# A change to a kernel

A Trainium2 kernel in raw Bass. Each change is traced through the code before it is run; then its result is given, and at the end why.

## The inputs

From the reference program:

~~~python
D_MODEL = 1024
BATCH = 1
SEQ = 256
DEPTH = 2
HEAD_DIM = 64
CONV_CH = 512
CONV_K = 3
FOX_HEADS = 8
FOX_WIDTH = FOX_HEADS * HEAD_DIM
EVEN_IN = 3 * CONV_CH + 3 * FOX_WIDTH + FOX_HEADS
Q_BLOCK = 128
NSA_GROUPS = 4
NSA_HPG = 4
NSA_HEADS = NSA_GROUPS * NSA_HPG
NSA_WIDTH = NSA_HEADS * HEAD_DIM
NSA_KV = NSA_GROUPS * HEAD_DIM
CMP_LEN = 32
CMP_STRIDE = 16
SLC_LEN = 64
SLC_TOPN = 16
WINDOW = 512
SLC_QCHUNK = 16
ODD_IN = NSA_WIDTH + 6 * NSA_KV + 3 * NSA_HEADS
REL_BUCKETS = 32
REL_MAX_DIST = 128
PEER_HEADS = 8
PEER_NKEYS = 128
PEER_EXPERTS = PEER_NKEYS * PEER_NKEYS
PEER_QDIM = 128
PEER_TOPK = 16
PEER_CHUNK = 128
N_EVEN = (DEPTH + 1) // 2
N_ODD = DEPTH // 2
EPS = 1e-6
NEG_INF = -1e30
FORCE_SCORE = 1e6
N_HEADS = D_MODEL // HEAD_DIM
SWA_Q_HEADS = N_HEADS // 2
SWA_KV_HEADS = max(1, SWA_Q_HEADS // 4)
MOBA_HEADS = N_HEADS - SWA_Q_HEADS
SWA_WIDTH = SWA_Q_HEADS * HEAD_DIM
SWA_KV_WIDTH = SWA_KV_HEADS * HEAD_DIM
MOBA_WIDTH = MOBA_HEADS * HEAD_DIM
def setup_inputs(seed=0):
    out = dict(first_inputs(seed))
    for name, value in second_inputs(seed + 1).items():
        if name != "x":
            out[name + "_2"] = value
    return out
def setup_inputs(seed=0):
    import zlib
    import numpy as np
    out = dict(_drawn_inputs(seed))
    spreads = {}
    factors = {'ada_b': 3.166,
     'even_q_g': 8.0,
     'even_k_g': 8.0,
     'odd_b_gate': 48.79,
     'odd_q_g': 8.0,
     'odd_k_g': 8.0,
     'odd_cmp_pos': 4.393,
     'ada_b_2': 2.764,
     'mix_b_in_2': 5.7,
     'attn_sinks_2': 4.736,
     'group_gain_2': 8.207,
     'rel_table': 4.234}
    for name, (base, spread) in spreads.items():
        noise = np.random.default_rng([zlib.crc32(name.encode()), seed]).standard_normal(out[name].shape)
        drawn = base * np.exp(spread * noise) if base else spread * noise
        out[name] = jnp.asarray(drawn.astype(out[name].dtype))
    for name, factor in factors.items():
        out[name] = (out[name] * factor).astype(out[name].dtype)
    return out
~~~

## The kernel

This version passes the check below. Parts that the changes do not touch are left out, as marked.

~~~python
import math
from contextlib import ExitStack
import numpy as np
import concourse.bass as bass
from concourse import mybir
F32 = mybir.dt.float32
F32R = mybir.dt.float32r
U32 = mybir.dt.uint32
ALU = mybir.AluOpType
ACT = mybir.ActivationFunctionType
AX = mybir.AxisListType
P = 128
S = 256
TT = S // P
D = 1024
KD = D // P
# ... lines 17 to 46 left out
NVEC = 30
# ... lines 48 to 74 left out
PHASES = ["mix0", "peer0", "mix1", "peer1", "ffn0", "hyb0", "ffn1", "ffn2", "hyb1", "ffn3"]
_SIZE = {"mix0": MIX0_UNITS, "mix1": MIX1_UNITS, "peer": PEER_UNITS, "ffn": FFN_UNITS, "hyb": HYB_UNITS}
def phase_units(name):
    return _SIZE[name] if name in _SIZE else _SIZE[name[:-1]]
def program(nc, xT, par, tab, vrow, cond, ada, stream, out):
    phases = PHASES
    start = {}
    units = 0
    for ph in phases:
# ... lines 84 to 89 left out
    split0, nsplit = {}, 0
    for ph in PHASES:
        split0[ph] = nsplit
        nsplit += {"p": 2 * NE - NPLAIN, "f": 3 * NF, "h": HYB_SPLIT, "m": 0}[ph[0]]
    xhi0, xlo0 = {}, {}
    xhis = xlos = 0
    for ph in PHASES:
        xhi0[ph], xlo0[ph] = xhis, xlos
# ... lines 98 to 101 left out
    for ph in PHASES[4:]:
        norm_no[ph] = k
        k += 2
    with ExitStack() as ctx:
# ... lines 106 to 117 left out
        ps = [ctx.enter_context(nc.psum_tensor(f"ps{i}", [P, 512], F32)) for i in range(8)]
        x = sb("x", [P, KD, S])
        hT = sb("hT", [P, KD, S])
        ring = sb("ring", [P, SLOTS, UNIT])
        mods = sb("mods", [P, NVEC, KD])
        prm = sb("prm", [P, NPAR])
        stat = sb("stat", [P, 2, S])
        acol = sb("acol", [P, KD])
# ... lines 126 to 204 left out
        cond_late = hT[:].rearrange("p a b -> p (a b)")[:, 0:D]
# ... lines 206 to 234 left out
        xlo = over("expert_x_low", "hT", [P, KD, S])
# ... lines 236 to 245 left out
        pq = stat
        xt = x[:].rearrange("p a b -> p (a b)").rearrange("p (t d) -> p t d", t=TT)
# ... lines 248 to 259 left out
        unit_done = sem("unit_done")
        setup_done = sem("setup_done")
        first_done = sem("first_done")
# ... lines 263 to 279 left out
        h_ready = sem("h_ready")
# ... lines 281 to 327 left out
        hx_ready = sem("hx_ready")
        hx_read = sem("hx_read")
# ... lines 330 to 366 left out
        xlo_ready = sem("xlo_ready")
# ... lines 368 to 378 left out
        def late_phase(ph):
            return PHASES.index(ph) >= 4
        def row_no(ph):
            return PHASES.index(ph) - 3
        def row_of(ph):
            return arow[:, 1 if ph.startswith("hyb") else 0, :]
        def row_arrived(ph):
            if ph.startswith("hyb"):
                return hyb_row_ready, 16 * (int(ph[-1]) + 1)
            return row_ready, 16 * (1 if ph == "peer1" else int(ph[-1]) + 2)
# ... lines 389 to 395 stand in the diff
            i = PHASES.index(ph) + 1
            return PHASES[i] if i < len(PHASES) and PHASES[i].startswith("hyb") else None
        def next_ffn(ph):
            i = phases.index(ph) + 1
            return phases[i] if i < len(phases) and phases[i].startswith("ffn") else None
        def cmp_cols(tt):
            o = (1 - tt) * P + CMP_LEN - 1
# ... lines 403 to 419 left out
        def wait_unit(pe, unit, it=0, per=0):
# ... lines 421 to 426 left out
        def parts_of(unit, n):
            if n in (split0["ffn0"] - 2, split0["ffn0"] - 1):
                return late[:, n % 2, :], low_of(unit)
            if n in (split0["ffn1"] + 2, split0["ffn2"] + 2, split0["ffn3"] + 2):
                return spare[:], low_of(unit)
            extra = late if n >= split0["ffn0"] else early
            four = n >= split0["ffn0"] or any(0 <= n - split0[ph] < DIRECT - NPLAIN for ph in ("peer0", "peer1"))
            return (extra if four and n % 4 >= 2 else whi)[:, n % 2, :], low_of(unit)
        def wait_used(eng, unit, it=0, per=0):
            eng.wait_ge(unit_done, it * per + unit + 1)
# ... lines 437 to 441 left out
        def _(sp):
# ... lines 443 to 454 left out
            with sp.Fori(1, rounds) as i:
                for s in range(SLOTS):
                    sp.wait_ge(unit_done, i * SLOTS + (s - SLOTS + 1))
                    sp.dma_start(ring[:, s], stream[i * SLOTS + s]).then_inc(loaded[s], 16)
            for u in range(rounds * SLOTS, first_late):
                sp.wait_ge(unit_done, u - SLOTS + 1)
                sp.dma_start(ring[:, u % SLOTS], stream[u]).then_inc(loaded[u % SLOTS], 16)
            rounds = (units - first_late) // LATE_SLOTS
            for k in range(min(LATE_SLOTS, units - first_late)):
                if k >= SLOTS:
                    sp.wait_ge(unit_done, first_late + k - LATE_SLOTS + 1)
                sp.dma_start(raw_of(first_late + k), stream[first_late + k]).then_inc(loaded_late[k], 16)
            if rounds > 1:
                with sp.Fori(1, rounds) as i:
                    for k in range(LATE_SLOTS):
                        sp.wait_ge(unit_done, i * LATE_SLOTS + (first_late + k - LATE_SLOTS + 1))
                        sp.dma_start(raw_of(first_late + k), stream[i * LATE_SLOTS + (first_late + k)]).then_inc(loaded_late[k], 16)
            for u in range(first_late + rounds * LATE_SLOTS, units):
                sp.wait_ge(unit_done, u - LATE_SLOTS + 1)
                sp.dma_start(raw_of(u), stream[u]).then_inc(loaded_late[(u - first_late) % LATE_SLOTS], 16)
            for tt in range(TT):
                sp.wait_ge(x_ready, KD * (len(phases) - 1) + 4 * (tt + 1))
                sp.dma_start(out[tt * P:(tt + 1) * P, :], xt[:, tt, :]).then_inc(out_done, 16)
# ... lines 478 to 484 stand in the diff
                    if h_from is not None:
                        pe.wait_ge(h_ready, h_from + kt + 1)
# ... lines 487 to 492 stand in the diff
                pe.wait_ge(wlo_ready, it * per + (n + 1))
                for kt in range(KD):
                    if x_from is not None and kt % 2 == 0:
                        pe.wait_ge(xlo_ready, x_from + kt // 2 + 1)
                    pe.matmul(out, hi[:, kt, :], xh[:, kt, :], start=(kt == 0), stop=False)
# ... lines 498 to 504 stand in the diff
                    pe.wait_ge(h_ready, h_from + kt + 1)
                    for out, (hi, lo) in zip(banks[:2], parts):
                        pe.matmul(out, hi[:, kt, :], xparts[:, 0, kt, :], start=(kt == 0), stop=False)
# ... lines 508 to 524 stand in the diff
                for tt in range(TT):
                    out = bank[:, tt * n:(tt + 1) * n]
                    for kt in range(KD):
                        mm = pe.matmul(out, hT[:, kt, tt * P:(tt + 1) * P], w[:, kt, 0:n],
                                       start=(kt == 0), stop=(kt == KD - 1 and brow is None))
                    if brow is not None:
                        mm = pe.matmul(out, ones[0:1, :], brow, start=False, stop=True)
                mm.then_inc(unit_done, 1)
            def busy(k, bank=ps[3]):
                for _ in range(k):
                    pe.matmul(bank[:, 0:P], ones, ones, start=True, stop=True)
            def sum_two(no, q):
                pe.wait_ge(sq_ready, 4 * no + q + 1)
                for kt in (2 * q, 2 * q + 1):
                    mm = pe.matmul(ps[0][:, 0:S], ones, sq[:, kt, :], start=(kt == 0), stop=(kt == KD - 1))
                if q == 3:
                    mm.then_inc(ss_ready, 1)
# ... lines 542 to 565 stand in the diff
                    toks = slice(tt * P, (tt + 1) * P)
                    for b in range(2):
                        cols = slice(b * 512, (b + 1) * 512)
                        for e, (hi, lo) in enumerate(parts):
                            for c, (part, w) in enumerate(((0, hi), (0, lo), (1, hi))):
                                if arrived and tt == b == 0:
                                    arrived(e, c)
                                mm = pe.matmul(ps[banks[tt][b]][:, :], lhs(e, part, toks), w[:, cols], start=False,
                                               stop=e == 1 and c == 2, skip_group_check=scaled)
                            if tt and b and e == 0:
                                mm.then_inc(unit_done, 1)
                        mm.then_inc(unit_done if tt and b else y_bank, 1)
# ... lines 578 to 599 left out
            def turn(g, k, inst):
                bank, pr = ps[6 + k % 2], prob[:, k % 2]
                pe.wait_ge(pn_ready, g + k + 1)
                if inst["kind"] == "cmp":
                    for tt in range(TT):
                        mm = pe.transpose(bank[0:NCMP, tt * P:(tt + 1) * P], pr[:, tt * NCMP:(tt + 1) * NCMP], ident)
                else:
                    for b in range(3):
                        mm = pe.transpose(bank[:, b * P:(b + 1) * P], pr[:, b * P:(b + 1) * P], ident)
                mm.then_inc(t_ready, 1)
# ... lines 610 to 624 left out
            def attend_pair(g, insts, before):
                for k in range(2):
                    turn(g, k, insts[k])
                for k in range(2):
                    attend(g, k, insts[k], before if k == 0 else ())
            def output(unit, first):
                for n in range(first, KD):
                    products(ps[4 + n // 2][:, (n % 2) * S:(n % 2 + 1) * S], unit + n, lambda kt: oT[:, kt, :])
            def spread(unit, n, f):
                hi, lo = parts_of(unit, n)
                pe.wait_ge(wlo_ready, n + 1)
                for tt in range(TT):
                    toks = slice(tt * P, (tt + 1) * P)
                    for c, (part, w) in enumerate(((0, hi), (0, lo), (1, hi))):
# ... lines 639 to 641 left out
                mm.then_inc(unit_done, 1)
            def spread_t(unit, n, a, it, per, first, last):
                hi, lo = parts_of(unit, n)
                pe.wait_ge(whi_ready, it * per + (n + 1))
                pe.wait_ge(ahi_ready, it * per + (a + 1))
                for tt in range(TT):
                    toks = slice(tt * P, (tt + 1) * P)
                    for c, (act_part, w) in enumerate(((ahi, hi), (ahi, lo), (alo, hi))):
# ... lines 650 to 656 left out
                mm.then_inc(unit_done, 1)
            def mix0(u):
                h = lambda kt: hT[:, kt, :]
                pe.wait_ge(ada_read, 2)
                busy(13, ps[4])
                products(ps[5][0:8, 0:S], u, h, m=8, h_from=0)
                u += 1
                for m in range(8):
                    if m >= 4:
                        pe.wait_ge(hn_out, m - 3)
                    products(ps[MIX0_BANK[m % 4]][:, 0:S], u + m, h)
# ... lines 668 to 680 left out
                def conv(c):
# ... lines 682 to 688 left out
                    products(ps[c % 2][:, 0:S], u + c, h)
# ... lines 690 to 698 left out
                for k in range(9):
# ... lines 700 to 709 left out
                    if k < 8:
                        turn(0, k, insts[k])
# ... lines 712 to 718 left out
                mm.then_inc(unit_done, 1)
                output(u, 1)
            def mix1(u):
                h = lambda kt: hT[:, kt, :]
                hn = hn0["mix1"]
                g = att0["mix1"]
                for n in range(8):
                    if n >= 4:
                        pe.wait_ge(hn_out, hn + n - 3)
                    products(ps[n % 4][:, 0:S], u + n, h, h_from=KD * norm_no_h["mix1"] if n == 0 else None)
# ... lines 729 to 773 left out
                def fill(j):
                    if j < 4:
                        if j >= 2:
                            pe.wait_ge(kv_raw, j - 1)
                        products(ps[2 + j % 2][:, 0:S], u + j, h)
# ... lines 779 to 781 left out
                    elif j < 14:
                        a, q = divmod(MIX1_COMPRESS.index(j), 4)
# ... lines 784 to 794 left out
                        mm.then_inc(unit_done, 1)
# ... lines 796 to 808 left out
                    elif j >= 20:
# ... lines 810 to 818 left out
                        if e:
                            mm.then_inc(unit_done, 1)
# ... lines 821 to 841 left out
                for k in range(49):
# ... lines 843 to 846 left out
                    if PIECE0 <= k < PIECE0 + 24:
# ... lines 848 to 853 left out
                        if j % 8 == 7:
                            pe.wait_ge(y_part, j + 1)
                            pe.sem_inc(unit_done, 2)
# ... lines 857 to 869 left out
                    if n in (4, 6):
                        sum_two(norm_no["peer1"], n // 2 - 2)
                pe.wait_ge(y_part, 32)
                pe.sem_inc(unit_done, 2)
                sum_two(norm_no["peer1"], 2)
                sum_two(norm_no["peer1"], 3)
            def hyb(ph, l, u):
# ... lines 877 to 883 stand in the diff
                products_split(ps[3][:, 0:S], u + 3, n, xparts[:, 0], xparts[:, 1], x_from=xlo0[ph])
                u, n = u + 4, n + 1
                pe.wait_ge(v_ready, 4 + 5 * l + 1)
                def out_row(j, tts):
                    hi, lo = parts_of(u + 14 + j, n + 11 + j)
                    pe.wait_ge(wlo_ready, n + 12 + j)
                    pe.wait_ge(og_low, KD * l + (2 * j + 1 if j < 4 else 2 * (j - 4) + 2))
                    for tt in tts:
                        toks = slice(tt * P, (tt + 1) * P)
                        for c, (part, w) in enumerate(((0, hi), (0, lo), (1, hi))):
# ... lines 894 to 900 left out
                    if 1 in tts:
                        mm.then_inc(unit_done, 1)
# ... lines 903 to 943 left out
                busy(15, ps[2])
            def ffn(ph, no, u):
                n = split0[ph]
                def column(c, it):
                    pe.wait_ge(ffn_h, it * 4 + (NF * no + c + 1))
                    for w in range(2):
# ... lines 950 to 956 stand in the diff
                        column(c, i)
                u, n = u + 2 * NF, n + 2 * NF
                for f in range(NF - 2):
                    pe.wait_ge(hlo_ready, NF * no + f + 1)
                    spread(u + f, n + f, f)
                pe.wait_ge(hlo_ready, NF * (no + 1))
# ... lines 963 to 966 left out
            def peer(ph, l, u):
                h = lambda kt: hT[:, kt, :]
                keys = pc("keys", l * NE, NE)
                def query(hd):
                    products(ps[hd % 2][:, 0:S], u + hd, h, h_from=KD * norm_no_h[ph] if hd == 0 else None)
# ... lines 972 to 986 left out
                n = split0[ph] - NPLAIN
                for e in range(NPLAIN):
                    pe.wait_ge(gelu_ready, NE * l + e + 1)
                    products(ps[e % 2][:, 0:S], u + e, h, freed=h_free if e == NPLAIN - 1 else None)
# ... lines 991 to 993 left out
                def expert_first(k):
                    parts = [[w.rearrange("p (k n) -> p k n", k=KD) for w in parts_of(u + k + e, n + k + e)] for e in range(2)]
                    pe.wait_ge(xhi_ready, xhi0[ph] + 4)
                    for e, (hi, lo) in enumerate(parts):
# ... lines 998 to 1000 left out
                        for kt in range(KD):
                            pe.matmul(out, hi[:, kt, :], xhi[:, kt, :], start=(kt == 0), stop=False)
                            pe.matmul(out, lo[:, kt, :], xhi[:, kt, :], start=False, stop=False)
                    for e, (hi, lo) in enumerate(parts):
                        out = ps[(k + e) % 2][:, 0:S]
                        for kt in range(KD):
                            if e == 0 and kt % 2 == 0:
                                pe.wait_ge(xlo_ready, xlo0[ph] + kt // 2 + 1)
                            mm = pe.matmul(out, hi[:, kt, :], xlo[:, kt, :], start=False, stop=(kt == KD - 1))
                        mm.then_inc(unit_done, 1)
# ... lines 1011 to 1025 left out
                for k in range(DIRECT, DIRECT + BEFORE):
                    if k == DIRECT + 2:
                        for tt in range(TT):
                            pe.wait_ge(route_ready, TT * l + tt + 1)
                            for w, out in enumerate((ps[4][:, 0:S], route_j, route_g)):
# ... lines 1031 to 1083 left out
            for ph in phases:
# ... lines 1085 to 1090 left out
                if ph == "mix0":
                    pe.wait_ge(tab_ready, 1)
                    for a, name in enumerate(("rel", "rel2")):
# ... lines 1094 to 1105 left out
                elif ph.startswith("ffn"):
                    ffn(ph, int(ph[-1]), u)
# ... lines 1108 to 1110 left out
        def _(act):
            def high(unit, n, it=0, per=0):
                hi, _ = parts_of(unit, n)
                wait_unit(act, unit, it, per)
                nc.scalar.copy(hi, raw_of(unit)).then_inc(whi_ready, 1)
# ... lines 1116 to 1118 left out
            def norm_in(no, ph):
                i = phases.index(ph)
# ... lines 1121 to 1126 left out
                nc.scalar.activation(stat[:, 0], ps[0][:, 0:S], ACT.Sqrt, bias=eps, scale=1.0 / D).then_inc(std_ready, 1)
                if ph.startswith("peer"):
                    have(ACT.Gelu_apprx_tanh)
            def shift(ph, vec):
                n = norm_no_h[ph]
                for kt in range(KD):
                    act.wait_ge(mid_ready, KD * n + kt + 1)
                    nc.scalar.activation(hT[:, kt, :], hT[:, kt, :], ACT.Identity, bias=mods[:, vec, kt:kt + 1]).then_inc(h_ready, 1)
            def turned_in(ph):
                for kt in range(KD):
                    act.wait_ge(hx_ready, KD * (PHASES.index(ph) - 4) + kt + 1)
                    out = xparts[:, 0, kt, :] if ph.startswith("ffn") else hT[:, kt, :]
                    nc.scalar.activation(out, hx(kt), ACT.Identity, bias=mods[:, vec_of(ph), kt:kt + 1],
                                         scale=acol[:, kt:kt + 1]).then_inc(h_ready, 1)
            def x_square(ph, k):
                act.wait_ge(x_ready, KD * PHASES.index(ph) + 2 * (k + 1))
                nc.scalar.activation(junk[:, k, :], piece_of(xt, k), ACT.Square, accum_out=x_sum[:, k:k + 1]).then_inc(x_squared, 1)
            def x_first_half(ph):
                act.wait_ge(x_ready, KD * PHASES.index(ph) + 4)
                nc.scalar.activation(junk[:, 0:2, :], xt[:, 0, :].rearrange("p (q n) -> p q n", q=2), ACT.Square,
# ... lines 1147 to 1149 left out
            def x_second_half(ph):
                act.drain()
                act.wait_ge(x_halved, PHASES.index(ph) - 2)
                nc.scalar.activation(x_root[:, 1:2], x_sum[:, 3:4], ACT.Sqrt, bias=x_half[:, 1:2], scale=1.0 / D).then_inc(x_rooted, 1)
            def norm_out(ph, unit_last):
                no = PHASES.index(ph) - 4
# ... lines 1156 to 1179 left out
            def next_high(ph, unit_last):
                nxt = next_ffn(ph)
                for k in range(3 if nxt else 0):
                    wait_used(act, unit_last - 3 + min(k, 1))
                    high(start[nxt] + k, split0[nxt] + k)
# ... lines 1185 to 1207 left out
            def attention(g, insts):
                exps(g, 0, insts[0])
                exps(g, 1, insts[1])
                for k, inst in enumerate(insts):
# ... lines 1212 to 1329 left out
            def hyb(ph, l, u):
                n = split0[ph]
                act.drain()
                for q in range(4):
                    nc.scalar.copy(xparts[:, 0, 2 * q:2 * q + 2, :], hT[:, 2 * q:2 * q + 2, :]).then_inc(xhi_ready, 1)
# ... lines 1335 to 1397 left out
            def ffn(ph, no, u):
                n = split0[ph]
# ... lines 1400 to 1402 left out
                def column(c, it=0, per=0, seen=0):
# ... lines 1404 to 1406 left out
                    if c == 0:
                        act.wait_ge(first_done, 2 * no + 2)
# ... lines 1409 to 1427 left out
            def peer(ph, l, u):
# ... lines 1429 to 1439 left out
                n = split0[ph] - NPLAIN
                act.wait_ge(x_saved, 16 * (l + 1))
                for q in range(4):
                    nc.scalar.copy(xhi[:, 2 * q:2 * q + 2, :], hT[:, 2 * q:2 * q + 2, :]).then_inc(xhi_ready, 1)
# ... lines 1444 to 1461 left out
                for j in range(DIRECT):
                    gelu(j)
                    if j in EXP_AFTER:
                        tt = EXP_AFTER.index(j)
# ... lines 1466 to 1507 left out
                for k in range(NE - ends, NE - 2):
# ... lines 1509 to 1512 left out
                    if l and k in (NE - 7, NE - 6):
                        act.wait_ge(x_turned, 1)
                        for e in (0, 1) if k == NE - 7 else (2, 3):
                            c = nc.scalar.copy(piece_of(xt, e), ps[e][:, :])
# ... lines 1517 to 1521 left out
                if l:
# ... lines 1523 to 1528 left out
                    high(start[nxt] + 2, split0[nxt] + 2)
# ... lines 1530 to 1537 left out
            for ph in phases:
# ... lines 1539 to 1546 left out
                if ph.startswith("ffn"):
# ... lines 1548 to 1555 left out
                elif ph.startswith("ffn"):
                    ffn(ph, int(ph[-1]), u)
# ... lines 1558 to 1563 left out
        def _(dve):
            V = nc.vector
            def low(unit, n, it=0, per=0):
                hi, lo = parts_of(unit, n)
                dve.wait_ge(whi_ready, it * per + (n + 1))
                V.tensor_tensor(out=lo, in0=raw_of(unit), in1=hi, op=ALU.subtract).then_inc(wlo_ready, 1)
            def norm_low(ph, xl, xh, freed=None):
                for q in range(4):
                    if freed is not None and q < 3:
                        dve.wait_ge(h_free, freed + q + 1)
                    elif freed is not None:
                        wait_used(dve, start[ph] + PH + NPLAIN - 1)
                    dve.wait_ge(xhi_ready, xhi0[ph] + q + 1)
                    V.tensor_tensor(out=xl[:, 2 * q:2 * q + 2, :], in0=hT[:, 2 * q:2 * q + 2, :],
                                    in1=xh[:, 2 * q:2 * q + 2, :], op=ALU.subtract).then_inc(xlo_ready, 1)
            def norm_in(ph, vec, gain):
                V.scalar_tensor_tensor(out=acol[:], in0=mods[:, vec + 1, :], scalar=1.0, in1=gain, op0=ALU.add, op1=ALU.mult)
                if ph != "mix0":
                    dve.wait_ge(std_ready, norm_no[ph] + 1)
                    V.reciprocal(stat[:, 1], stat[:, 0])
                dve.drain()
                for kt in range(KD):
                    V.scalar_tensor_tensor(out=hT[:, kt, :], in0=x[:, kt, :], scalar=acol[:, kt:kt + 1], in1=stat[:, 1],
                                           op0=ALU.mult, op1=ALU.mult).then_inc(mid_ready, 1)
            def gain_of(ph):
                vec = vec_of(ph)
                V.scalar_tensor_tensor(out=acol[:], in0=mods[:, vec + 1, :], scalar=1.0,
                                       in1=pc("pre", KD * ((norm_no[ph] - 4) // 2), KD), op0=ALU.add, op1=ALU.mult)
            def gate_columns(ph):
                hybrid = ph.startswith("hyb")
                V.scalar_tensor_tensor(out=gate_cols[:, int(hybrid)], in0=mods[:, vec_of(ph) + 2, :], scalar=1.0 if hybrid else 0.5,
                                       in1=pc("post", KD * ((norm_no[ph] - 4) // 2), KD), op0=ALU.mult,
                                       op1=ALU.mult).then_inc(gate_made, 1)
            def halved(out, sums, semaphore, count, signal, constant=EPS):
                dve.wait_ge(semaphore, count)
                V.tensor_scalar(out, sums, 1.0 / D, constant, ALU.mult, ALU.add).then_inc(signal, 1)
            def x_halved_of(ph):
                no = PHASES.index(ph) - 3
                halved(x_half[:, 1:2], x_sum[:, 2:3], x_squared, 2 * no + 1, x_halved)
            def x_scaled_of(ph, tt):
                no = PHASES.index(ph) - 3
                dve.wait_ge(x_rooted, TT * no + tt + 1)
                V.reciprocal(x_inv[:, tt:tt + 1], x_root[:, tt:tt + 1])
                dve.drain()
# ... lines 1608 to 1623 stand in the diff
                else:
                    wait_used(dve, start[ph] + phase_units(ph) - 1)
            def add_gated(ph):
                nxt = next_ffn(ph)
                low(start[nxt] + 1, split0[nxt] + 1)
                row = row_of(ph)
                dve.wait_ge(*row_arrived(ph))
# ... lines 1631 to 1636 left out
                def add(k):
                    V.tensor_tensor(out=piece_of(xt, k), in0=piece_of(xt, k), in1=piece_of(yt, k), op=ALU.add).then_inc(x_ready, 2)
                for k in range(4):
                    gated(k)
                    add(k)
# ... lines 1642 to 1644 left out
            def add_normed(ph):
                no = PHASES.index(ph) - 4
# ... lines 1647 to 1649 left out
                for k in range(2 if nxt else 0):
                    low(start[nxt] + k, split0[nxt] + k)
# ... lines 1652 to 1663 left out
                def add(k):
                    V.scalar_tensor_tensor(out=piece_of(xt, k), in0=piece_of(yt, k), scalar=y_inv[:, k // 2:k // 2 + 1],
                                           in1=piece_of(xt, k), op0=ALU.mult, op1=ALU.add).then_inc(x_ready, 2)
# ... lines 1667 to 1670 left out
                add(0)
                y_halved_of(1)
                add(1)
# ... lines 1674 to 1676 left out
                add(2)
                add(3)
# ... lines 1679 to 1685 left out
            def add_plain(ph, vec):
# ... lines 1687 to 1691 left out
                for n in range(KD):
                    if turned:
                        dve.wait_ge(y_turned, 4 * int(ph[-1]) + n // 2 + 1)
                    V.scalar_tensor_tensor(out=x[:, n, :], in0=y_of(n, 0 if turned else 4), scalar=mods[:, vec + 2, n:n + 1], in1=x[:, n, :],
                                           op0=ALU.mult, op1=ALU.add).then_inc(x_ready, 1)
# ... lines 1697 to 1704 left out
            def lowest(g, k, inst):
# ... lines 1706 to 1709 left out
                for tt in range(TT):
# ... lines 1711 to 1720 left out
                    m = V.tensor_tensor_reduce(out=neg[:, b, cols], in0=bank[:, cols], in1=bias, scale=1.0, scalar=first,
                                               op0=ALU.add, op1=ALU.min, accum_out=negm[:, b, tt:tt + 1])
                m.then_inc(neg_ready, 1)
            def normalize(g, k, inst):
                b = k % 2
                dve.wait_ge(exp_ready, g + k + 1)
                if "sink" in inst:
                    V.tensor_tensor(out=rows[:, b, :], in0=rows[:, b, :], in1=sink_e[:, b, :], op=ALU.add)
# ... lines 1729 to 1744 left out
            def ada_unit(c, k, n, cond_row):
# ... lines 1746 to 1752 left out
                V.tensor_tensor_reduce(out=w, in0=w, in1=cond_row, scale=1.0, scalar=0.0, op0=ALU.mult, op1=ALU.add,
                                       accum_out=vsum[:, c, k:k + 1]).then_inc(ada_used, 1)
            def ada_take(v, c):
                dve.drain()
                V.tensor_tensor(out=mods[:, v, :], in0=vsum[:, c, :],
                                in1=pc("adab").rearrange("p (v k) -> p v k", v=NVEC)[:, v, :], op=ALU.add).then_inc(ada_read, 1)
# ... lines 1759 to 1763 left out
            def mix0(u):
                V.memset(u_pad[:, 0:2], 0.0)
                dve.wait_ge(tab_read, 1)
                for a, name in enumerate(("mask", "mask2")):
                    m0 = TAB[name][0]
                    m = V.tensor_tensor(out=erow[0:16, a, :], in0=ps[2 + a][0:16, :], in1=tabs[0:16, m0:m0 + 512], op=ALU.add)
                m.then_inc(tab_ready, 1)
                wait_used(dve, u)
                V.tensor_scalar(ftmp[0:8, 0, :], ps[5][0:8, 0:S], pc("bf")[0:8, :], None, ALU.add)
# ... lines 1773 to 1796 left out
                V.tensor_tensor_scan(cum[0:8, :], ftmp[0:8, 2, :], ftmp[0:8, 1, :], 0.0, ALU.mult, ALU.add).then_inc(cum_ready, 1)
# ... lines 1798 to 1800 left out
                def conv_mid(r):
# ... lines 1802 to 1808 left out
                    V.scalar_tensor_tensor(out=conv_t[:, 1, :], in0=u_pad[:, 1:S + 1], scalar=wc[1], in1=conv_t[:, 0, :],
                                           op0=ALU.mult, op1=ALU.add)
                    dve.drain()
                    V.scalar_tensor_tensor(out=conv_t[:, 0, :], in0=u_pad[:, 2:S + 2], scalar=wc[2], in1=conv_t[:, 1, :],
                                           op0=ALU.mult, op1=ALU.add)
# ... lines 1814 to 1835 left out
            def mix1(u, vec):
# ... lines 1837 to 1849 left out
                V.tensor_tensor(out=gsum, in0=ps[7][:, 0:TT * 48].rearrange("p (a b) -> p a b", a=TT),
                                in1=pc("bgate").unsqueeze(1).to_broadcast([P, TT, 48]), op=ALU.add).then_inc(gate_z, 1)
                g3 = gates[:].rearrange("p t (h y) -> p t h y", y=3)
                g6 = gates[:].rearrange("p t (a f j y) -> p t a f j y", a=2, f=2, j=4)
                def lowest1(k):
# ... lines 1855 to 1862 left out
                    for tt in range(TT):
# ... lines 1864 to 1868 left out
                        m = V.tensor_tensor_reduce(out=neg3[b][:, cols], in0=bank[:, cols], in1=bias, scale=1.0, scalar=FMAX,
                                                   op0=ALU.add, op1=ALU.min, accum_out=negm3[:, b, tt:tt + 1])
# ... lines 1871 to 1884 left out
                def add_piece(j, bank):
                    n = j % KD
                    dve.wait_ge(y_part, j + 1)
                    return V.scalar_tensor_tensor(out=x[:, n, :], in0=bank[:, 0:S], scalar=mods[:, vec + 2, n:n + 1],
                                                  in1=x[:, n, :], op0=ALU.mult, op1=ALU.add)
# ... lines 1890 to 1895 left out
                for k in range(48):
# ... lines 1897 to 1906 left out
                    if k in (20, 24, 36):
                        take_pair((20, 24, 36).index(k))
# ... lines 1909 to 1915 left out
            def hyb(ph, l, u):
                bcol = prm[:, COL["mixb"][0] + 13 * l:COL["mixb"][0] + 13 * l + 13]
                def project(out, bank, col, scale):
                    V.tensor_scalar(out, bank[:, 0:S], col, scale, ALU.add, ALU.mult).then_inc(q_ready, 1)
# ... lines 1920 to 1923 left out
                n = split0[ph]
                norm_low(ph, xparts[:, 1], xparts[:, 0])
                low(u + 3, n)
                wait_used(dve, u)
                project(ks[:, 1], ps[1], bcol[:, 4:5], 1.0)
                low(u + 4, n + 1)
                wait_used(dve, u + 3)
                project(qs[:, 0], ps[3], bcol[:, 0:1], -SCALE)
                low(u + 5, n + 2)
# ... lines 1933 to 1941 left out
                for i in range(4):
# ... lines 1943 to 1949 left out
                    low(b + 2, m + 2)
# ... lines 1951 to 1962 left out
                    if i == 3:
                        low(b + 3, m + 3)
# ... lines 1965 to 1969 left out
                    if i < 3:
                        low(b + 4, m + 3)
                    for k in range(2):
                        normalize(g, k, causal[k])
                    low(b + 5 if i < 3 else b + 4, m + 4)
# ... lines 1975 to 1978 left out
                low(u + 3, n + 3)
                low(u + 4, n + 4)
# ... lines 1981 to 1986 left out
                for j in range(5, KD):
                    low(u + j, n + j)
            def ffn(ph, no, u):
                n = split0[ph]
                m = ADA_FFN + 32 * no
                for f in range(NF):
                    e = f % 2
                    g, k = u + 2 * f, n + 2 * f
                    low(g + 3, k + 3)
# ... lines 1996 to 2002 left out
                    if f == 0:
                        dve.wait_ge(first_done, 2 * no + 2)
                    V.tensor_tensor(out=hid[:, e, :], in0=ps[2 * e + 1][:, 0:S], in1=sl[:, e, :],
                                    op=ALU.mult).then_inc(ffn_h, 1)
                    low(g + 4, k + 4)
# ... lines 2008 to 2011 left out
                for f in range(NF - 2):
                    if f < NF - 3:
                        low(u + f + 3, n + f + 3)
# ... lines 2015 to 2021 left out
                    if f == 12 and ph != phases[-1]:
                        gain_of(phases[phases.index(ph) + 1])
            def peer(ph, l, u):
                u += PH
                n = split0[ph] - NPLAIN
                steps, lows = [0], [NPLAIN + POOL_LOWS]
                def step():
# ... lines 2029 to 2033 left out
                    if steps[0] >= PLAIN_STEPS and lows[0] < DIRECT + 2:
                        low(u + lows[0], n + lows[0])
# ... lines 2036 to 2041 left out
                def gates(tt):
                    dve.wait_ge(rexp_out, TT * l + tt + 1)
                    e3 = r_out[:, tt, 2, :].rearrange("p (h k) -> p h k", h=PH)
                    V.tensor_reduce(r_sum, e3, AX.X, ALU.add)
# ... lines 2046 to 2068 left out
                for tt in range(TT):
# ... lines 2070 to 2090 left out
                    for h in groups(PH, 3):
                        V.tensor_tensor(out=cand[:, h], in0=sv4[:, h, 0, :].unsqueeze(2).to_broadcast([P, TOPK, TOPK]),
                                        in1=sv4[:, h, 1, :].unsqueeze(1).to_broadcast([P, TOPK, TOPK]), op=ALU.add)
# ... lines 2094 to 2120 left out
                    for w in range(2):
                        for c in range(0, PH, 2):
# ... lines 2123 to 2132 left out
                            V.tensor_reduce(r_out[:, tt, w, k0:k0 + 2 * TOPK], eq, AX.X, ALU.add)
# ... lines 2134 to 2154 left out
                for j in range(DIRECT, DIRECT + BEFORE):
                    low(u + j + 2, n + j + 2)
# ... lines 2157 to 2169 left out
                with dve.Fori(0, SINGLE // 4) as i:
                    for e in range(4):
                        weigh(e, i, 4)
                        low(u + DIRECT + BEFORE + e + 2, n + DIRECT + BEFORE + e + 2, i, 4)
# ... lines 2174 to 2246 left out
            for ph in phases:
                vec = vec_of(ph)
# ... lines 2249 to 2270 left out
        def _(pool):
            G = nc.gpsimd
            def low(unit, n):
                hi, lo = parts_of(unit, n)
                pool.wait_ge(whi_ready, n + 1)
                G.tensor_tensor(out=lo, in0=raw_of(unit), in1=hi, op=ALU.subtract).then_inc(wlo_ready, 1)
# ... lines 2277 to 2290 left out
            def mix1():
                g = att0["mix1"]
                pool.wait_ge(x_ready, KD * phases.index("mix1"))
# ... lines 2294 to 2305 left out
                def blocks(a):
                    pool.wait_ge(kv_raw, 2 * a + 2)
                    for c in range(2):
                        src = kcv[:, 2 * a + c, :]
                        toks = bass.AP(src.tensor, src.offset, [list(src.ap[0]), [1, CMP_LEN], [16, NCMP]])
                        G.tensor_tensor(out=blk[:, a, :, c, :], in0=toks,
                                        in1=pc("pos", a * CMP_LEN, CMP_LEN).unsqueeze(2).to_broadcast([P, CMP_LEN, NCMP]),
                                        op=ALU.add).then_inc(blk_ready, 1)
# ... lines 2314 to 2323 left out
            def hyb(ph, l):
                pool.wait_ge(x_ready, KD * phases.index(ph))
                if l == 0:
                    pool.dma_start(vr[0:1, :, :, :], vrow).then_inc(vr_in, 16)
                def add_squares(r):
# ... lines 2329 to 2331 left out
                    G.tensor_tensor(out=sq[:, first, :], in0=sq[:, first, :], in1=sq[:, chunk, :], op=ALU.add).then_inc(osq_added, 1)
# ... lines 2333 to 2343 left out
            def peer(ph, l):
                pool.wait_ge(x_ready, KD * phases.index(ph))
# ... lines 2346 to 2353 left out
                parts = [gate_hi[:].bitcast(F32), gate_lo[:]]
# ... lines 2355 to 2365 left out
                pool.wait_ge(unit_done, start[ph] + PH + NE)
# ... lines 2367 to 2369 left out
                for q in range(m, m + 48):
                    if q >= m + SLOTS:
                        pool.wait_ge(ada_used, q - SLOTS + 1)
                    else:
                        pool.wait_ge(unit_done, start[ph] + PH + NE + 1 + q - m)
# ... lines 2375 to 2381 left out
            def ffn(ph, no):
                if no == 0:
                    pool.wait_ge(x_ready, KD * phases.index(ph))
# ... lines 2385 to 2424 left out
norm_no_h = {ph: i for i, ph in enumerate(PHASES)}
# ... lines 2426 to 2447 left out
def weight_stream(a):
# ... lines 2449 to 2467 left out
    def ffn(l, n):
# ... lines 2469 to 2493 left out
def packed_params(a):
# ... lines 2495 to 2510 left out
    parts = {
# ... lines 2512 to 2558 left out
~~~

## The check

Each version is built for the chip and then run in the instruction-level simulator with its race detector on. The run must end, and the outputs must be finite and agree with the reference within bounds. A version can fail by a data race, a semaphore race, a deadlock, NaN or inf, wrong values, a read of memory that it has not written, or a refusal by the build. The simulator fills memory that was never written with NaN and refuses most reads of bytes that still belong to an earlier tile.

## Change 1, to the kernel above

~~~diff
--- before.py
+++ after.py
@@ -389,7 +389,7 @@
         def piece_of(a, k):
             return a[:, k // 2, k % 2 * 512:(k % 2 + 1) * 512]
         def hx(kt):
-            return ps[4 + kt % 4][:, kt // 4 * S:(kt // 4 + 1) * S]
+            return ps[(4, 5, 6, 7, 3, 5, 6, 7)[kt]][:, kt // 5 * S:(kt // 5 + 1) * S]
         def banks_of(ph):
             return HYB_BANK if ph.startswith("hyb") else Y_BANK
         def next_hyb(ph):
@@ -478,7 +478,7 @@
             sp.wait_ge(out_done, 16 * TT)
         @block.tensor
         def _(pe):
-            def products(out, unit, rhs, it=0, per=0, m=P, h_from=None, freed=None):
+            def products(out, unit, rhs, it=0, per=0, m=P, h_from=None, freed=None, after=None):
                 w = slot_of(unit)
                 wait_unit(pe, unit, it, per)
                 for kt in range(KD):
@@ -487,6 +487,8 @@
                     mm = pe.matmul(out, w[:, kt, 0:m], rhs(kt), start=(kt == 0), stop=(kt == KD - 1))
                     if freed is not None and kt in (1, 3, 5):
                         mm.then_inc(freed, 1)
+                    if after:
+                        after(kt)
                 mm.then_inc(unit_done, 1)
             def products_split(out, unit, n, xh, xl, it=0, per=0, x_from=None):
                 hi, lo = (w.rearrange("p (k n) -> p k n", k=KD) for w in parts_of(unit, n))
@@ -498,7 +500,7 @@
                     pe.matmul(out, hi[:, kt, :], xl[:, kt, :], start=False, stop=False)
                     mm = pe.matmul(out, lo[:, kt, :], xh[:, kt, :], start=False, stop=(kt == KD - 1))
                 mm.then_inc(unit_done, 1)
-            def products_first(banks, unit, n, x_from, h_from):
+            def products_first(banks, unit, n, x_from, h_from, after):
                 parts = [[w.rearrange("p (k n) -> p k n", k=KD) for w in parts_of(unit + e, n + e)] for e in range(3)]
                 pe.wait_ge(wlo_ready, n + 2)
                 for kt in range(KD):
@@ -508,17 +510,18 @@
                         mm = pe.matmul(out, lo[:, kt, :], xparts[:, 0, kt, :], start=False, stop=False)
                         if kt == KD - 1:
                             mm.then_inc(unit_done, 1)
+                    after(kt)
                 pe.wait_ge(wlo_ready, n + 3)
                 out, (hi, lo) = banks[2], parts[2]
                 for kt in range(KD):
                     pe.matmul(out, hi[:, kt, :], xparts[:, 0, kt, :], start=(kt == 0), stop=False)
                     pe.matmul(out, lo[:, kt, :], xparts[:, 0, kt, :], start=False, stop=False)
-                for e, (out, (hi, lo)) in enumerate(zip(banks, parts)):
-                    for kt in range(KD):
-                        if e == 0:
-                            pe.wait_ge(xlo_ready, x_from + kt + 1)
+                for kt in range(KD):
+                    pe.wait_ge(xlo_ready, x_from + kt + 1)
+                    for e, (out, (hi, lo)) in enumerate(zip(banks, parts)):
                         mm = pe.matmul(out, hi[:, kt, :], xparts[:, 1, kt, :], start=False, stop=(kt == KD - 1))
-                    mm.then_inc(first_done if e < 2 else unit_done, 1)
+                        if kt == KD - 1:
+                            mm.then_inc(first_done if e < 2 else unit_done, 1)
             def products_t(bank, unit, n=P, it=0, per=0, brow=None):
                 w = slot_of(unit)
                 wait_unit(pe, unit, it, per)
@@ -542,24 +545,26 @@
             def sum_squares(no):
                 for q in range(4):
                     sum_two(no, q)
+            def turn_tile(tt, kt):
+                return pe.matmul(hx(kt)[:, tt * P:(tt + 1) * P], xt[:, tt, kt * P:(kt + 1) * P], stat[:, tt, 0:P],
+                                 start=True, stop=True)
             def turn_x(ph):
                 i = PHASES.index(ph)
-                ffn_before = sum(a.startswith("ffn") for a in PHASES[:i])
-                def turn(tt, kt):
-                    return pe.matmul(hx(kt)[:, tt * P:(tt + 1) * P], xt[:, tt, kt * P:(kt + 1) * P], stat[:, tt, 0:P],
-                                     start=True, stop=True)
                 pe.wait_ge(x_scaled, TT * (i - 4) + 1)
                 for kt in range(5):
-                    turn(0, kt)
+                    turn_tile(0, kt)
                 pe.wait_ge(x_scaled, TT * (i - 4) + 2)
-                for kt in range(KD):
-                    if kt >= 4:
-                        pe.wait_ge(h_ready, KD * norm_no_h[ph] + kt - 3)
-                        if ph.startswith("ffn"):
-                            pe.wait_ge(hx_read, KD * ffn_before + kt - 3)
-                    turn(1, kt).then_inc(hx_ready, 1)
+                for kt in range(5):
+                    turn_tile(1, kt).then_inc(hx_ready, 1)
                     if kt < 3:
-                        turn(0, kt + 5)
+                        turn_tile(0, kt + 5)
+            def turn_more(ph, kt):
+                i = PHASES.index(ph)
+                if 1 <= kt < 4:
+                    pe.wait_ge(h_ready, KD * norm_no_h[ph] + kt + 1)
+                    if ph.startswith("ffn"):
+                        pe.wait_ge(hx_read, KD * int(ph[-1]) + kt + 1)
+                    turn_tile(1, kt + 4).then_inc(hx_ready, 1)
             def finish(unit, n, banks, lhs, arrived=None, scaled=False):
                 parts = [parts_of(unit + e, n + e) for e in range(2)]
                 for tt in range(TT):
@@ -877,7 +882,7 @@
                 h = lambda kt: hT[:, kt, :]
                 n = split0[ph]
                 q0 = 13 * l
-                products(ps[1][:, 0:S], u, h, h_from=KD * norm_no_h[ph])
+                products(ps[1][:, 0:S], u, h, h_from=KD * norm_no_h[ph], after=lambda kt: turn_more(ph, kt))
                 pe.wait_ge(vr_in, 16)
                 products_t(ps[2], u + 1, brow=vr[0:1, l, 0, :])
                 products_t(ps[0], u + 2, brow=vr[0:1, l, 1, :])
@@ -950,7 +955,8 @@
                         products_split(ps[2 * (c % 2) + w][:, 0:S], u + 2 * c + w, n + 2 * c + w,
                                        xparts[:, 0], xparts[:, 1], it, 8)
                 pe.wait_ge(ffn_h, NF * no + 2)
-                products_first([ps[w][:, 0:S] for w in range(3)], u, n, xlo0[ph], KD * norm_no_h[ph])
+                products_first([ps[w][:, 0:S] for w in range(3)], u, n, xlo0[ph], KD * norm_no_h[ph],
+                               lambda kt: turn_more(ph, kt))
                 products_split(ps[3][:, 0:S], u + 3, n + 3, xparts[:, 0], xparts[:, 1])
                 with pe.Fori(0, NF // 4) as i:
                     for c in range(2, 6):
@@ -1608,16 +1614,23 @@
                 V.tensor_scalar(stat[:, tt, 0:P], ident, x_inv[:, tt:tt + 1], None, ALU.mult).then_inc(x_scaled, 1)
             def turned_in(ph):
                 vec = vec_of(ph)
-                for q in range(4):
-                    for kt in (2 * q, 2 * q + 1):
-                        dve.wait_ge(h_ready, KD * norm_no_h[ph] + kt + 1)
-                        V.tensor_scalar(hT[:, kt, :], hx(kt), acol[:, kt:kt + 1], mods[:, vec, kt:kt + 1], ALU.mult,
-                                        ALU.add).then_inc(hx_read, 1)
-                    dve.drain()
+                def whole(kt):
+                    dve.wait_ge(h_ready, KD * norm_no_h[ph] + kt + 1)
+                    V.tensor_scalar(hT[:, kt, :], hx(kt), acol[:, kt:kt + 1], mods[:, vec, kt:kt + 1], ALU.mult,
+                                    ALU.add).then_inc(hx_read, 1)
+                def rest(q):
                     V.tensor_tensor(out=xparts[:, 1, 2 * q:2 * q + 2, :], in0=hT[:, 2 * q:2 * q + 2, :],
                                     in1=xparts[:, 0, 2 * q:2 * q + 2, :], op=ALU.subtract).then_inc(xlo_ready, 2)
-                    if q == 1:
-                        low(start[ph] + 2, split0[ph] + 2)
+                for kt in range(6):
+                    whole(kt)
+                low(start[ph] + 2, split0[ph] + 2)
+                rest(0)
+                rest(1)
+                whole(6)
+                whole(7)
+                rest(2)
+                dve.drain()
+                rest(3)
             def y_arrived(ph, k):
                 if k < 3:
                     dve.wait_ge(y_bank, 3 * row_no(ph) + k + 1)
~~~

### Trace

1. The hunks, in order.
- `hx`: chunk kt moves from bank 4+kt%4 to banks (4,5,6,7,3,5,6,7), column half kt//5. Bank ps[3] is newly used.
- `products`: gains the hook `after(kt)`, called after each matmul.
- `products_first`: gains `after(kt)` in the first loop; the last loop becomes kt-outer; the `xlo_ready` waits, `first_done` and `unit_done` move with it.
- `turn_x`: keeps 13 turns and drops its `h_ready`/`hx_read` waits; `turn_more` issues turn(1,5..7) with new waits.
- `hyb` and `ffn` on TensorE pass `turn_more` as the hook.
- VectorE `turned_in`: reordered into `whole` and `rest`, with one drain in place of four.

2. Layout of `hx`, S=256. kt=0..3: ps[4..7][:,0:256]; kt=4: ps[3][:,0:256]; kt=5,6,7: ps[5],ps[6],ps[7][:,256:512]. All eight regions are disjoint and inside the 512 columns. Each turn writes 128 columns with start=True, stop=True. The Trainium skill (PSUM — Partial Sum Buffer) states that a first matmul clears the bank's written-bits and leaves data alone. No group accumulates in these banks during the turns, so earlier halves survive.

3. Who writes each chunk before it is read? `turn_x` writes (0,0..4), then (1,0),(0,5),(1,1),(0,6),(1,2),(0,7),(1,3),(1,4). `turn_more` with kt=1,2,3 writes (1,5),(1,6),(1,7). That is 16 tiles, each once. `hx_ready` gets 5+3=8 increments in kt order, which fits `act.wait_ge(hx_ready, KD*(index-4)+kt+1)`. Increment kt+1 sits on turn(1,kt), and matmuls complete in program order, so turn(0,kt) is done as well.

4. Bank conflict inside `turn_x`: does ScalarE read a bank that TensorE still writes? ScalarE reads hx(0) in ps[4] after increment 1; nothing later writes ps[4]. The following write (0,5) goes to ps[5] and precedes (1,1), whose increment releases the read of ps[5]. Likewise (0,6) into ps[6] precedes (1,2), and (0,7) into ps[7] precedes (1,3). After increment 4 only (1,4) into ps[3] remains. The old wait at kt=4 guarded ps[4], which chunk 4 has left; its removal costs nothing.

5. `turn_more`, kt=1: writes ps[5][:,384:512]. Readers of ps[5] so far are ScalarE and, in ffn phases, VectorE on hx(1). It waits `h_ready >= 8*norm_no_h[ph]+2` (ScalarE finished chunk 1) and `hx_read >= 8*int(ph[-1])+2` (VectorE finished `whole(1)`). kt=2: ps[6], counts +3. kt=3: ps[7], counts +4. `int(ph[-1])` is 0,1,2,3 for ffn0..ffn3; the old `ffn_before` gave 0, 1, 2, 3 for the same phases, so the base agrees. The next readers of that bank, on hx(5..7), wait for `hx_ready` 6..8 and then `h_ready`. ScalarE and VectorE on one bank: ScalarE's hx(5) follows turn(1,5), which follows `whole(1)`; `whole(5)` waits `h_ready` +6. Ordered both ways.

6. The new bank ps[3], earlier users. Is ps[3] free when turn(0,4) writes it? That write follows `pe.wait_ge(x_scaled, TT*(i-4)+1)`. The values of `Y_BANK` and `HYB_BANK` are left out, as are `gated` and `y_of`. If a result of the previous phase lay in ps[3], a reader that this wait does not cover could overlap this write. The printed lines also show `ps[e]` for e in 0..3 copied by ScalarE in peer1 into `xt`, and `xt` must be complete before `x_scaled`. In `add_normed`, `add(2)` and `add(3)` read `yt`, not a bank by name. The printed code shows no unordered reader; the point stays open on unseen lines.

7. ps[3], later writers. In ffn: `products_split(ps[3][:,0:S], u+3, ...)` follows `products_first`, whose last loop waits `xlo_ready >= x_from+8`. That comes from `rest(3)`, after the drain and after `whole(4)`, which itself waited for ScalarE's read (`h_ready` +5). In hyb: `products` waits `h_ready` for every kt up to +8 before `products_split(ps[3], ...)`, and only ScalarE reads hx there. `busy` defaults to ps[3]; the printed calls name ps[4] and ps[2].

8. The open groups. `turn_more` runs between accumulating matmuls into ps[0], ps[1] (ffn) or ps[1] (hyb) and writes ps[5..7]. Different banks, so no written-bits of an open group are cleared. `stat` and `xt` are now read later; their next writers belong to the end of the phase, behind `unit_done` increments that follow these turns.

9. Deadlock, ffn. TensorE waits `ffn_h`, then `wlo_ready >= n+2`, then `h_ready` +1..+4 with turns 5,6,7 inserted after kt=1,2,3. Chunks 0..4 are ready from `turn_x`. Before, all eight chunks were turned ahead of those two waits; now ScalarE's chunk 5 depends on them. `wlo_ready` n+2 comes from `low(start[nxt]+k)` for k=0,1 in `add_normed` (or k=1 in `add_gated`), printed ahead of the adds and so ahead of `turned_in`. `ffn_h >= NF*no+2` needs a base of 2 for ffn0 before any column runs, and earlier phases supply it afterwards; its source is left out. VectorE: `whole(5)` needs `h_ready` +6, from turn(1,5), which needs `whole(1)`, already past. `low(start+2)` needs `whi_ready` n+3 from `next_high` k=2 (for ffn0 from `high(start[nxt] + 2, split0[nxt] + 2)` in ScalarE's `peer`), in the previous phase. `whole(6)`, `whole(7)` need turns that need `whole(2)`, `whole(3)`. TensorE's first loop needs only ScalarE for kt=4..7, and `wlo_ready` n+3 arrives from the `low` after `whole(5)`. No cycle. In hyb the same chain holds without VectorE; `wait_unit` depends on loads, not on ScalarE's chunks.

10. VectorE read-after-write on `hT`. The Trainium skill (VectorE: DVE Perf Modes) warns that consecutive VectorE instructions are not safe on a read-after-write without a semaphore, and that one intervening instruction removes the stale read. `rest(0)` reads chunks 0,1, written by `whole(0)`, `whole(1)`, with four `whole` and a `low` between; `rest(1)` reads 2,3. `rest(2)` reads 4,5; after `whole(5)` come `low`, `rest(0)`, `rest(1)`, `whole(6)`, `whole(7)`, five instructions. `rest(3)` follows `dve.drain()`. No explicit drain or `hx_read` wait covers `rest(0..2)`, yet there is a semaphore chain: `whole(5)` waits `h_ready` +6, behind turn(1,5), behind `hx_read` +2, so chunks 0,1 are complete before `rest(0)`. For `rest(1)`: `whole(5)` implies only chunks 0,1; chunks 2,3 are covered by distance alone, and the wait in `low` is on a `whi_ready` count from the previous phase. For `rest(2)`: `whole(7)` implies `hx_read` +4, chunks 0..3, not 4,5; again distance alone. On the chip that distance suffices by the cited statement. The kernel uses spacing elsewhere too, as in `gated(k); add(k)`, whose lines are partly left out. Whether the detector accepts distance, the Trainium skill does not say.

11. The high part read by `rest`: `xparts[:,0,kt]` is written by ScalarE, and `whole(kt)` waited `h_ready` for each. `xlo_ready` rises by 2 in q order to +8, matching waits +1..+8.

12. Last loop of `products_first`. At kt=7: e=0,1 increment `first_done`, e=2 increments `unit_done`; totals are 2 and 1 as before. Consumers wait `first_done >= 2*no+2` and then read ps[0], ps[1], while the remaining matmul writes ps[2]. Each group's `stop` is still its last matmul.

13. Weighing. Banks, counts and waits close on printed lines, and no deadlock or unwritten read appears. The riskiest accesses are `rest(1)` and `rest(2)` reading `hT` without a drain, closed by the intervening `low`, `rest(0)` and `whole(6)`, `whole(7)`, and turn(0,4) into ps[3], closed by the `x_scaled` wait as far as printed. A data race at one of these is the only possible fault and neither is certain. The forecast is a pass.

Verdict before the run: it passes the check (chance of passing: 62 in 100).

### Result

The version failed with a data race.

~~~text
RaceCondition: Single-core race (core 0)
READ(hT) without proper synchronization with prior op WRITE(hT) which is DVE instruction #2665, but this READ is only synchronized with DVE instructions through #2664.
Prior Instruction I-15695 : DVE TensorScalarPtr wait:S[h_ready]>=35 out=[dt.float32@hT_set+512:[[2048, 128], [1, 256]]] in=[dt.float32@ps6_set:[[512, 128], [1, 256]], dt.float32@acol_set+2:[[8, 128], [1, 1]], dt.float32@mods_set+98:[[240, 128], [1, 1]]] op0=AluOpType.mult reverse0=False op1=AluOpType.add reverse1=False apply_transpose=False is_tensor_scalar_addr=False is_scalar_tensor_tensor=False is_tensor_tensor_scan=False negate_second_output=False  update:S[hx_read]++1
Current Instruction I-15705 : DVE TensorTensor out=[dt.float32r@norm_parts_58_set+2560:[[4096, 128], [1, 512]]] in=[dt.float32@hT_set+512:[[2048, 128], [1, 512]], dt.float32r@norm_parts_58_set+512:[[4096, 128], [1, 512]]] op=AluOpType.subtract  update:S[xlo_ready]+=2
~~~

## Trying a fix

Step 10 found this. `h_ready>=35` is 8*4+2+1, so #2665 is `whole(2)` in ffn0. The current read at `hT` +512 is `rest(1)`, ordered only through #2664, `whole(1)`. Distance gives no ordering; `rest(2)` has the same slip. One drain before `rest(0)` covers both.

~~~diff
--- before.py
+++ after.py
@@ -1625,4 +1625,5 @@
                     whole(kt)
                 low(start[ph] + 2, split0[ph] + 2)
+                dve.drain()
                 rest(0)
                 rest(1)
~~~

The drain follows `whole(0)` to `whole(5)`, so chunks 0 to 5 are complete before `rest(0)`, `rest(1)` and `rest(2)`; chunks 6 and 7 keep their own drain. It waits only for VectorE work already issued, so it changes no count and adds no cycle. The remaining risk is the earlier write of turn(0,4) into `ps[3]` in phases after ffn0, against readers on left-out lines. A pass is more likely than not. Chance of passing: 76 in 100.

The patched version passed the check.

The pass confirms that the one drain clears the reported read, and no second fault appears. `rest(2)` never failed alone, so its gap rests on the code, and the patched version was not run on a chip. The drain is real order and cures the fault. By the code, the same drain placed before `rest(1)` would cover the same two reads, since the `h_ready` chain of step 10 already covers `rest(0)`; that placement was not run.

## Why change 1 failed

The rule comes from the message: a same-engine read needs a wait or drain that covers the write. Before the change, a `dve.drain()` stood before each subtract. The Trainium skill (VectorE: DVE Perf Modes) reports a measurement in which one intervening VectorE instruction removes the stale read, and five stand between this pair, so likely only the checker objects (not run on a chip).

The trace in hindsight. Step 10 counted the gap correctly, but step 13 called the read "closed by the intervening `low`, `rest(0)`". It assumed without checking that the race detector accepts spacing, though step 10 had left that open. A measurement on the chip was used to settle a question about the checker.

The support in step 10, "uses spacing elsewhere too, as in `gated(k); add(k)`", is unsound: those calls are adjacent and the body of `gated` is not printed. The printed code points the other way: `norm_in`, `x_scaled_of`, `ada_take` and `conv_mid` each put `dve.drain()` before a dependent VectorE read, and the change itself keeps one before `rest(3)`. The cited page also says that AWS's compiler treats such a read as needing a semaphore.

A read that no wait or drain covers called for a forecast of a data race, not a pass. The other suspicion, `turn_tile(0, 4)` into `ps[3]`, stays in the patched version, which passes. Step 6 argued there that `xt` must be complete before `x_scaled`, and `turn_tile(0, 4)` waits for an `x_scaled` count. The pass bears out that the write is ordered after the earlier users of `ps[3]`, but the lines that order it are not all printed. The counts in steps 3, 5 and 12 hold.

To carry over. When a change removes or moves a `dve.drain()` in raw Bass, trace for each VectorE read of VectorE-written data the drain or semaphore chain that reaches its last writer. Where the chain stops short and only intervening instructions remain, expect the race detector to object.
